# A change to a kernel

A Trainium2 kernel in raw Bass. Each change is traced through the code before it is run; then its result is given, and at the end why.

## The inputs

From the reference program:

~~~python
D_MODEL = 1024
BATCH = 1
SEQ = 512
DEPTH = 1
DEC_BATCH = 8
DEC_SEQ = 1
PAST_LEN = 4096
PAGE_SIZE = 128
CHUNK = 128
A_HEADS = 8
A_HEAD_DIM = D_MODEL // A_HEADS
A_WIDTH = A_HEADS * A_HEAD_DIM
B_HEAD_DIM = 64
B_HEADS = D_MODEL // B_HEAD_DIM
B_WIDTH = B_HEADS * B_HEAD_DIM
W_LORA = 64
A_LORA = 64
G_LORA = 128
SHIFT_WIDTH = 3 * B_WIDTH + W_LORA + A_LORA + G_LORA
OFF_U = 0
OFF_V = A_WIDTH
OFF_SHIFT = 2 * A_WIDTH
OFF_GATE_A = OFF_SHIFT + SHIFT_WIDTH
OFF_GATE_B = OFF_GATE_A + D_MODEL
IN_COLS = OFF_GATE_B + D_MODEL
N_GROUPS = 4
EXPERTS_PER_GROUP = 8
N_EXPERTS = N_GROUPS * EXPERTS_PER_GROUP
TOP_K = 2
D_EXPERT = 256
RMS_EPS = 1e-6
LN_EPS = 1e-5
GN_EPS = 64e-5
kernel_name = 'hybrid_sgu_rwkv7_hmoe_step'
~~~

The reference program's inputs, by name, type and shape:

~~~text
x_prompt: float32 [1, 512, 1024]
x_sample: float32 [8, 1, 1024]
state_wkv: float32 [1, 8, 16, 64, 64]
state_shift: float32 [1, 8, 3328]
norm_mix_w: float32 [1, 1024]
w_in: float32 [1, 1024, 7424]
sgu_ln_w: float32 [1, 8, 128]
sgu_ln_b: float32 [1, 8, 128]
sgu_w_s: float32 [1, 8, 128, 128]
sgu_b: float32 [1, 8, 128]
rwkv_mu: float32 [1, 3328]
w_lora_up: float32 [1, 64, 1024]
w_bias: float32 [1, 1024]
a_lora_up: float32 [1, 64, 1024]
a_bias: float32 [1, 1024]
g_lora_up: float32 [1, 128, 1024]
k_k: float32 [1, 1024]
k_a: float32 [1, 1024]
r_k: float32 [1, 16, 64]
lnx_w: float32 [1, 16, 64]
lnx_b: float32 [1, 16, 64]
proj_a: float32 [1, 1024, 1024]
proj_b: float32 [1, 1024, 1024]
w_out: float32 [1, 1024, 1024]
norm_ffn_w: float32 [1, 1024]
router_group: float32 [1, 1024, 4]
router_group_bias: float32 [1, 4]
router_expert: float32 [1, 1024, 32]
router_expert_bias: float32 [1, 32]
moe_w_gate: float32 [1, 32, 1024, 256]
moe_w_up: float32 [1, 32, 1024, 256]
moe_w_down: float32 [1, 32, 256, 1024]
norm_final_w: float32 [1024]
~~~

## The kernel

This version passes the check below. Parts that the changes do not touch are left out, as marked.

~~~python
import math
from contextlib import ExitStack
import concourse.bass as bass
from concourse import mybir
F32 = mybir.dt.float32
I32 = mybir.dt.int32
ALU = mybir.AluOpType
ACT = mybir.ActivationFunctionType
AX = mybir.AxisListType
P = 128
D = 1024
NK = D // P
TP = 512
TS = 8
T = TP + TS
TH = T // 2
NT = TP // P
HD = 64
NP = D // P
CH = 64
NC = TP // CH
G = 2
GP = NP // G
# ... lines 24 to 31 left out
NG = 4
# ... lines 33 to 43 left out
class Steps:
    def __init__(self, eng, sem, base=0):
        self.eng, self.sem, self.n, self.base = eng, sem, 0, base
    def did(self, ins):
        ins.then_inc(self.sem, 1)
        self.n += 1
    def wait(self):
        self.eng.wait_ge(self.sem, self.base + self.n)
# ... lines 52 to 61 left out
        step.did(eng.scalar_tensor_tensor(out=t, in0=t, scalar=-0.5, in1=x, op0=ALU.mult, op1=ALU.mult))
        step.wait()
        step.did(eng.scalar_tensor_tensor(out=y, in0=t, scalar=1.5, in1=y, op0=ALU.add, op1=ALU.mult))
# ... lines 65 to 67 left out
def split(ap):
    return ap.rearrange("p (a t) -> p a t", a=2)
def vec(m, name):
    start, rows = VEC[name]
    return m.vecs[:, start:start + rows]
def open_phase(nc):
    ctx, sems = ExitStack(), []
    def sem(name):
        sems.append(nc.alloc_semaphore(name))
        return sems[-1]
    def close():
        nc.clear_and_free_semaphores(sems)
        nc.all_engine_barrier()
# ... lines 81 to 94 stand in the diff
    step.did(eng.memset(m.causal[:, :], 1.0))
    select(m.ident[:, :], ALU.not_equal, 0, [[-1, P]], 1, 1.0)
    step.wait()
    eng.sem_inc(s_ident, 1)
    step.wait()
    step.did(eng.memset(m.headones[0:HD, 0:HD], 1.0))
    step.did(eng.memset(m.headones[HD:P, HD:P], 1.0))
    select(m.below[:, :], ALU.is_gt, 0, [[1, P]], -1, 0.0)
    for half in range(2):
        rows = m.causal[HD * half:HD * (half + 1), :]
        select(rows[:, 0:CH], ALU.is_gt, 0, [[1, CH]], -1, 0.0)
        select(rows[:, CH:P], ALU.is_ge, 0, [[1, CH]], -1, 0.0)
    for n, b in enumerate((1,) + LEVELS):
        odd = wide[:, n, :].rearrange("p (a two b) -> p a two b", two=2, b=b)[:, :, 1, :]
        step.wait()
        step.did(eng.memset(odd, 1.0))
# ... lines 111 to 124 stand in the diff
    ctx, sb, ps, sem = open_phase(nc)
    with ctx:
        x = sb("x_tok", [P, NT + 1, D])
        sq = sb("x_sq", [P, D])
        rows = sb("vec_rows", [P, P])
        shift_rows = sb("shift_rows", [TS, SHIFT])
        ms = sb("x_ms", [P, NT + 1])
# ... lines 132 to 138 stand in the diff
        s_x = [sem(f"t_x{j}") for j in range(NT + 1)]
        s_vec, s_shift, s_sq, s_ms, s_rstd, s_scaled, s_xt, s_xe, s_zero = \
            (sem("t_" + n) for n in ("vec", "shift", "sq", "ms", "rstd", "scaled", "xt", "xe", "zero"))
        s_vt, s_ve, s_st, s_se = (sem("t_" + n) for n in ("vt", "ve", "st", "se"))
        s_ident, s_const = sem("t_ident"), sem("t_const")
# ... lines 144 to 150 stand in the diff
                eng.dma_start(x[:, j, :], a["x_prompt"][0, j * P:(j + 1) * P, :]).then_inc(s_x[j], 16)
            eng.dma_start(x[0:TS, NT, :], a["x_sample"][:, 0, :]).then_inc(s_x[NT], 16)
        @block.scalar
        def _(eng):
            for name, (start, n) in VEC.items():
                ap = m.flat[name]
                eng.dma_start(rows[start:start + n, :], ap.rearrange("(r c) -> r c", c=P)).then_inc(s_vec, 16)
            eng.dma_start(shift_rows[:, :], a["state_shift"][0]).then_inc(s_shift, 16)
            eng.wait_ge(s_zero, 1)
            for j in range(NT + 1):
                n = P if j < NT else TS
                eng.wait_ge(s_x[j], 16)
# ... lines 163 to 166 left out
        def _(eng):
# ... lines 168 to 170 left out
            eng.wait_ge(s_st, 1)
# ... lines 172 to 175 left out
            rsqrt(eng, Steps(eng, s_rstd), rstd[:, :], ms[:, :], half[:, :])
# ... lines 177 to 180 left out
            for j in range(NT + 1):
                n = P if j < NT else TS
                for h in range(2):
                    eng.wait_ge(s_xt, 2 * j + h + 1)
                    w = vec(m, "norm_mix_w")[:, 4 * h:4 * h + 4].unsqueeze(2).to_broadcast([P, 4, n])
# ... lines 186 to 188 left out
        def _(eng):
            eng.wait_ge(s_ident, 1)
            eng.wait_ge(s_vec, 16 * len(VEC))
            eng.transpose(psv[:, 0:NVEC], rows[0:NVEC, :], m.ident[0:NVEC, 0:NVEC]).then_inc(s_vt, 1)
            eng.wait_ge(s_shift, 16)
            for c in range(NSH):
                last = eng.transpose(pss[:, c * TS:(c + 1) * TS], shift_rows[:, c * P:(c + 1) * P], m.ident[0:TS, 0:TS])
            last.then_inc(s_st, 1)
            for j in range(NT + 1):
                n = P if j < NT else TS
                eng.wait_ge(s_scaled, j + 1)
                for h in range(2):
                    if j >= 2:
                        eng.wait_ge(s_xe, 2 * (j - 2) + h + 1)
                    for k in range(4):
                        kk = 4 * h + k
                        last = eng.transpose(psx[:, 2 * (j % 2) + h, k * n:(k + 1) * n], x[0:n, j, kk * P:(kk + 1) * P],
                                             m.ident[0:n, 0:n])
# ... lines 207 to 211 left out
    step.did(eng.scalar_tensor_tensor(out=out, in0=diff[:, :], scalar=mu, in1=cols[:, 1:T + 1],
                                      op0=ALU.mult, op1=ALU.add))
# ... lines 214 to 222 left out
def phase_lora_inputs(nc, m, a):
    ctx, sb, ps, sem = open_phase(nc)
    with ctx:
# ... lines 226 to 234 left out
        s_w = [sem("l_w0"), sem("l_w1")]
# ... lines 236 to 238 left out
        def _(eng):
            for n in range(2):
                at = OFF_SHIFT + 3 * D + n * P
                eng.dma_start(w[:, n], w_cols(a["w_in"], slice(at, at + P))).then_inc(s_w[n], 16)
# ... lines 243 to 249 left out
        def _(eng):
            for n in range(2):
                eng.wait_ge(s_w[n], 16)
                project(eng, psp[:, n], w[:, n], m.xT).then_inc(s_p, 1)
            eng.wait_ge(s_wm, 1)
            for h in range(NP):
                last = eng.transpose(psw[:, h // 4, (h % 4) * P:(h % 4 + 1) * P], ws[:, h, :], m.ident[:, :])
# ... lines 257 to 260 left out
        def _(eng):
            for n in range(2):
                eng.wait_ge(s_p, n + 1)
                eng.activation(split(cols[:, n, 1:T + 1]), halves(psp[:, n]), ACT.Copy).then_inc(s_e, 1)
            eng.wait_ge(s_xs, 1)
            eng.activation(m.lora_in[0:HD, :], xs[0:HD, 0, :], ACT.Tanh)
            eng.activation(m.lora_in[HD:P, :], xs[HD:P, 0, :], ACT.Copy)
# ... lines 268 to 270 left out
        def _(eng):
            step = Steps(eng, s_step)
# ... lines 273 to 290 left out
def phase_rkv(nc, m, a):
    ctx, sb, ps, sem = open_phase(nc)
    with ctx:
# ... lines 294 to 304 left out
        carry = sb("rk_carry", [P, NC, CH + 1])
# ... lines 306 to 308 left out
        s_w = [sem("r_w0"), sem("r_w1")]
# ... lines 310 to 317 left out
        def _(eng):
            def load(slot, pair):
                for j in range(3):
                    eng.dma_start(w[:, slot, j], w_cols(a["w_in"], bass.ds(pair * P + (OFF_SHIFT + j * D), P)))\
                       .then_inc(s_w[slot], 16)
                eng.dma_start(lw[0:HD, slot, :], a["w_lora_up"][0, :, bass.ds(pair * P, P)]).then_inc(s_w[slot], 16)
                eng.dma_start(lw[HD:P, slot, :], a["a_lora_up"][0, :, bass.ds(pair * P, P)]).then_inc(s_w[slot], 16)
# ... lines 325 to 331 left out
        def _(eng):
            with eng.Fori(0, NP // 2) as i:
                for h in range(2):
# ... lines 335 to 344 left out
                    eng.wait_ge(s_w[h], i * 80 + 80)
# ... lines 346 to 363 left out
        def _(eng):
            eng.sem_inc(s_cols, 2)
            with eng.Fori(0, NP // 2) as i:
                for h in range(2):
                    def copy_cols(j):
                        eng.wait_ge(s_proj, i * 6 + (3 * h + j + 1))
                        eng.wait_ge(used[j], i * 2 + h + 1)
                        eng.activation(split(cols[j][:, 1:T + 1]), halves(psp[(3 * h + j) % 2]), ACT.Copy).then_inc(s_cols, 1)
# ... lines 372 to 389 left out
        def _(eng):
            step = Steps(eng, s_step)
            for c in cols:
                step.did(eng.memset(c[:, 0:1], 0.0))
            step.did(eng.memset(m.cum[:, :, :].rearrange("p n (c t) -> p n c t", t=CH + 1)[:, :, :, 0:1], 0.0))
# ... lines 395 to 401 left out
            with eng.Fori(0, NP // 2) as i:
                body = Steps(eng, s_step, i * RKV_STEPS + first)
                for h in range(2):
# ... lines 405 to 417 left out
                    body.did(eng.tensor_scalar(at(m.cum).rearrange("p (c t) -> p c t", t=CH + 1)[:, :, 1:CH + 1],
                                               tw[:, 0:TP].rearrange("p (c t) -> p c t", t=CH),
# ... lines 420 to 453 left out
def phase_chunks(nc, m, a):
    ctx, sb, ps, sem = open_phase(nc)
    with ctx:
        pi = sb("ck_pi", [P, NP, CH])
        L = sb("ck_L", [P, NP, 2, P])
        bk = sb("ck_bk", [P, NP, P])
        bkt = sb("ck_bkt", [P, NP, P])
        wv = sb("ck_wv", [P, NP, 2, HD])
        mbs = [sb(f"ck_mb{n}", [P, NP, P]) for n in range(2)]
        nb = sb("ck_nb", [P, NP, CH])
        a1 = sb("ck_a1", [P, NP, CH])
        X = sb("ck_X", [P, NP, CH])
        Z = sb("ck_Z", [P, NP, CH])
        W = sb("ck_W", [P, NP, CH])
        rh = sb("ck_rh", [P, NP, HD])
        st = sb("ck_st", [P, NP, HD])
        sh = m.lora_in[0:3 * NSH, 0:3 * P].rearrange("r (n c) -> r n c", n=3)
        sto = bkt[0:HD]
        bank = [[ps(f"ck_b{g}{n}", [P, 512]) for n in range(4)] for g in range(G)]
        s_step, s_zero, s_px, s_pi, s_ar, s_bk, s_fin, s_sto, s_out = \
            (sem("k_" + n) for n in ("step", "zero", "px", "pi", "ar", "bk", "fin", "sto", "out"))
# ... lines 475 to 487 stand in the diff
        def b4(ap):
            return ap[:, 0:GP * P].rearrange("p (n c) -> p n c", c=P)
        def b64(ap, at=0):
            return ap[:, at:at + GP * HD].rearrange("p (n c) -> p n c", c=HD)
        lo, hi = slice(0, HD), slice(HD, P)
        def own_blocks(eng, out, weights, moving, g):
            for n in range(GP):
                p = g * GP + n
# ... lines 496 to 501 stand in the diff
            return m.cum[:, :, c * (CH + 1) + first:c * (CH + 1) + last]
        def a_r_rows(eng, c, rows, which):
            at = tokens(c)
            eng.tensor_tensor(L[rows, :, which, 0:CH], m.kk[rows, :, at], running(c, 0, CH)[rows], ALU.mult).then_inc(s_ar, 1)
            eng.tensor_tensor(L[rows, :, which, CH:P], m.r[rows, :, at], running(c, 1, CH + 1)[rows], ALU.mult)\
               .then_inc(s_ar, 1)
        def b_k_rows(eng, c, rows):
            at = tokens(c)
            others = hi if rows == lo else lo
            eng.tensor_tensor(bk[rows, :, rows], m.br[rows, :, at], pi[rows, :, :], ALU.mult).then_inc(s_bk, 1)
            eng.tensor_tensor(bk[rows, :, others], m.k[rows, :, at], pi[rows, :, :], ALU.mult).then_inc(s_bk, 1)
        @block.tensor
        def _(eng):
            def scores(c, g):
                b = bank[g]
                eng.wait_ge(s_ar, c * 4 + 4)
                eng.wait_ge(s_bk, c * 4 + 4)
                if c:
                    eng.wait_ge(s_rh_e[g], 2 * c)
                    eng.wait_ge(s_w_e[g], c * NL)
                for n in range(GP):
                    p = g * GP + n
                    for rows, which in ((lo, 0), (hi, 1)):
                        eng.matmul(b4(b[0])[rows, n, :], bk[rows, p, rows], L[rows, p, which, :], start=True, stop=True)
                    for rows, others, which in ((lo, hi, 0), (hi, lo, 1)):
                        last = eng.matmul(b4(b[1])[others, n, :], bk[rows, p, others], L[rows, p, which, :],
                                          start=True, stop=True)
                last.then_inc(s_eo[g], 1)
            def turn_n(c, g):
                eng.wait_ge(s_nb[g], c + 1)
                eng.wait_ge(s_mb[g], c + 1)
                for n in range(GP):
                    for rows in (lo, hi):
                        last = eng.matmul(b64(bank[g][0])[rows, n, :], nb[rows, g * GP + n, :], m.ident[rows, rows],
                                          start=True, stop=True)
                last.then_inc(s_nt[g], 1)
            def turn_bk_v(c, g):
                b = bank[g]
                if c:
                    eng.wait_ge(s_st[g], c)
                    eng.wait_ge(s_y_e[g], c)
                elif g == 1:
                    eng.wait_ge(s_sh_e, 1)
                    eng.wait_ge(s_sv_e, 1)
# ... lines 546 to 556 stand in the diff
                    if lv == 0:
                        eng.wait_ge(s_a1[g], c + 1)
# ... lines 559 to 576 stand in the diff
                for n in range(GP):
                    p = g * GP + n
                    eng.matmul(b64(b[0])[lo, n, :], L[:, p, 0, 0:CH], wv[:, p, 0, :], start=True, stop=True)
                    eng.matmul(b64(b[0])[hi, n, :], L[:, p, 1, 0:CH], wv[:, p, 1, :], start=True, stop=True)
                for n in range(GP):
                    p = g * GP + n
                    eng.matmul(b64(b[0], GP * HD)[lo, n, :], wv[:, p, 0, :], L[:, p, 0, CH:P], start=True, stop=True)
                    last = eng.matmul(b64(b[0], GP * HD)[hi, n, :], wv[:, p, 1, :], L[:, p, 1, CH:P], start=True, stop=True)
# ... lines 585 to 591 stand in the diff
                eng.wait_ge(s_u_e[g], c * 2 + 2)
                for n in range(GP):
                    p = g * GP + n
                    eng.matmul(b64(b[2])[lo, n, :], bkt[:, p, 0:HD], wv[:, p, 0, :], start=True, stop=True)
                    last = eng.matmul(b64(b[2])[hi, n, :], bkt[:, p, HD:P], wv[:, p, 1, :], start=True, stop=True)
                last.then_inc(s_s[g], 1)
                mb = mbs[c % 2]
                for n in range(GP):
                    p = g * GP + n
                    eng.matmul(b64(b[3])[lo, n, :], wv[lo, p, 0, :], mb[lo, p, CH:P], start=True, stop=True)
                    last = eng.matmul(b64(b[3])[hi, n, :], wv[hi, p, 1, :], mb[hi, p, CH:P], start=True, stop=True)
                last.then_inc(s_y[g], 1)
            for n in range(3):
                last = eng.transpose(bank[1][2][0:3 * NSH, n * P:(n + 1) * P],
                                     m.shift_last[:, 3 * n:3 * n + 3, :].rearrange("p t c -> p (t c)"), m.ident[:, :])
# ... lines 607 to 610 left out
            for n in range(6):
                for rows in (lo, hi):
                    last = eng.matmul(bank[1][3][rows, n * HD:(n + 1) * HD],
                                      W[rows, n, :], m.ident[rows, rows], start=True, stop=True)
            last.then_inc(s_sv, 1)
            for c in range(NC):
                for g in range(G):
                    turn_n(c, g)
                for g in range(G):
# ... lines 620 to 622 left out
                for g in range(G):
                    old_state(c, g)
                for lv in range(2, NL):
                    level(c, lv)
                if c + 1 < NC:
                    scores(c + 1, 0)
                for g in range(G):
# ... lines 630 to 632 left out
                for g in range(G):
                    new_state(c, g)
            for g in range(G):
                eng.wait_ge(s_st[g], NC)
                for n in range(GP):
                    last = eng.transpose(b4(bank[g][2])[0:HD, n, :], st[:, g * GP + n, :], m.ident[:, :])
                last.then_inc(s_fin, 1)
        @block.scalar
        def _(eng):
            def exponentials(c):
                eng.wait_ge(s_bk, c * 4)
                eng.activation(pi[:, :, :], running(c, 1, CH + 1), ACT.Exp, scale=-1.0).then_inc(s_pi, 1)
                eng.wait_ge(s_pi, c + 1)
                eng.activation(running(c, 0, CH + 1), running(c, 0, CH + 1), ACT.Exp).then_inc(s_px, 1)
            exponentials(0)
            eng.activation(W[:, 1, :].rearrange("p (b n) -> p b n", b=TS), m.lw_sample[:, :, :].rearrange("p n b -> p b n"),
                           ACT.Exp).then_inc(s_lw, 1)
            for n, t in ((0, m.r), (2, m.k), (3, m.v), (4, m.kk), (5, m.br)):
                eng.activation(W[:, n, :].rearrange("p (b n) -> p b n", b=TS), t[:, :, TP:T].rearrange("p n b -> p b n"),
                               ACT.Copy).then_inc(s_lw, 1)
            eng.wait_ge(s_sh, 1)
            eng.activation(sh[:, :, :], bank[1][2][0:3 * NSH, 0:3 * P].rearrange("r (n c) -> r n c", n=3), ACT.Copy)\
               .then_inc(s_sh_e, 1)
            eng.wait_ge(s_sv, 1)
            eng.activation(m.sv[:, :, :], bank[1][3][:, 0:6 * HD].rearrange("p (n j) -> p n j", n=6), ACT.Copy)\
               .then_inc(s_sv_e, 1)
            for c in range(NC):
                for g in range(G):
                    eng.wait_ge(s_nt[g], c + 1)
                    eng.activation(a1[:, grp(g), :], b64(bank[g][0]), ACT.Copy).then_inc(s_a1[g], 1)
                for g in range(G):
                    if c:
                        eng.wait_ge(s_st[g], c)
                        eng.wait_ge(s_y[g], c)
                        eng.activation(wv[lo, grp(g), 0, :], st[lo, grp(g), :], ACT.Copy).then_inc(s_s0[g], 1)
# ... lines 668 to 683 stand in the diff
                        for g in range(G):
                            eng.wait_ge(s_rhs[g], c + 1)
                            eng.activation(rh[:, grp(g), :], b64(bank[g][0]), ACT.Copy).then_inc(s_rh_e[g], 1)
                            eng.activation(m.r[:, grp(g), tokens(c)], b64(bank[g][0], GP * HD), ACT.Copy).then_inc(s_rh_e[g], 1)
                for g in range(G):
                    eng.wait_ge(s_u[g], c + 1)
                    eng.activation(wv[lo, grp(g), 0, :], b64(bank[g][2])[lo], ACT.Copy).then_inc(s_u_e[g], 1)
            for g in range(G):
                eng.wait_ge(s_fin, g + 1)
                eng.activation(sto[:, grp(g), :], b4(bank[g][2])[0:HD], ACT.Copy).then_inc(s_sto, 1)
        @block.vector
        def _(eng):
            step = Steps(eng, s_step)
            def masked_n(c, g):
                eng.wait_ge(s_eo[g], c + 1)
                eng.tensor_tensor(mbs[c % 2][:, grp(g), :], b4(bank[g][0]),
                                  m.causal[:, :].unsqueeze(1).to_broadcast([P, GP, P]), ALU.mult).then_inc(s_mb[g], 1)
            def masked_k(c, g, rows, which):
                mask = m.causal[:, :].unsqueeze(1).to_broadcast([P, GP, P])
                eng.wait_ge(s_eo[g], c + 1)
                eng.tensor_tensor(L[rows, grp(g), which, :], b4(bank[g][1])[rows], mask[rows], ALU.mult).then_inc(s_lk[g], 1)
            def corrected(c, g):
                eng.wait_ge(s_u[g], c + 1)
                eng.tensor_copy(wv[hi, grp(g), 1, :], b64(bank[g][2])[hi]).then_inc(s_u_e[g], 1)
            def new_state(c, g):
                eng.wait_ge(s_s[g], c + 1)
                if c:
                    eng.wait_ge(s_s0[g], c * 2 + 2)
                step.did(eng.tensor_tensor(st[:, grp(g), :], b64(bank[g][2]), st[:, grp(g), :], ALU.add))
                step.wait()
                eng.tensor_tensor(st[:, grp(g), :], st[:, grp(g), :],
                                  running(c, CH, CH + 1)[:, grp(g), :].to_broadcast([P, GP, HD]), ALU.mult).then_inc(s_st[g], 1)
                y = m.r[:, grp(g), tokens(c)]
                eng.wait_ge(s_y[g], c + 1)
                eng.wait_ge(s_rh_e[g], c * 2 + 2)
                eng.tensor_tensor(y, b64(bank[g][3]), y, ALU.add).then_inc(s_y_e[g], 1)
            eng.wait_ge(s_pi, 1)
            b_k_rows(eng, 0, lo)
            eng.wait_ge(s_px, 1)
            a_r_rows(eng, 0, lo, 0)
            a_r_rows(eng, 0, hi, 1)
            for g in range(G):
                masked_n(0, g)
            for g in range(G):
                masked_k(0, g, hi, 0)
# ... lines 729 to 738 stand in the diff
                    for g in range(G):
                        eng.wait_ge(s_w[g], c * NL + lv + 1)
                        eng.tensor_tensor(W[:, grp(g), :], b64(bank[g][1]),
                                          m.levels[:, lv + 1, :].unsqueeze(1).to_broadcast([P, GP, CH]), ALU.mult)\
                           .then_inc(s_w_e[g], 1)
                    if lv == 2 and c + 1 < NC:
                        eng.wait_ge(s_px, c + 2)
                        eng.wait_ge(s_rhs[0], c + 1)
                        eng.wait_ge(s_rhs[1], c + 1)
                        a_r_rows(eng, c + 1, lo, 0)
                if c + 1 < NC:
                    masked_n(c + 1, 0)
                    masked_k(c + 1, 0, hi, 0)
                for g in range(G):
                    corrected(c, g)
                if c + 1 < NC:
                    masked_k(c + 1, 0, lo, 1)
                    masked_n(c + 1, 1)
                for g in range(G):
                    new_state(c, g)
                if c + 1 < NC:
                    masked_k(c + 1, 1, hi, 0)
                    masked_k(c + 1, 1, lo, 1)
        @block.gpsimd
        def _(eng):
            def with_diagonal(c, g):
                eng.wait_ge(s_mb[g], c + 1)
                eng.tensor_tensor(nb[:, grp(g), :], mbs[c % 2][:, grp(g), 0:CH],
                                  m.ident2[:, :].unsqueeze(1).to_broadcast([P, GP, CH]), ALU.add).then_inc(s_nb[g], 1)
                eng.wait_ge(s_nb[g], c + 1)
                if c:
                    eng.wait_ge(s_u[g], c)
                eng.tensor_tensor(X[:, grp(g), :], nb[:, grp(g), :],
                                  m.levels[:, 0, :].unsqueeze(1).to_broadcast([P, GP, CH]), ALU.mult).then_inc(s_x1[g], 1)
            eng.memset(st[:, :, :], 0.0).then_inc(s_zero, 1)
            eng.memset(wv[:, :, :, :], 0.0).then_inc(s_zero, 1)
            eng.wait_ge(s_zero, 2)
            for g in range(G):
                eng.sem_inc(s_s0[g], 2)
            eng.wait_ge(s_pi, 1)
            b_k_rows(eng, 0, hi)
            for g in range(G):
                with_diagonal(0, g)
            for c in range(NC - 1):
                eng.wait_ge(s_pi, c + 2)
                eng.wait_ge(s_tb[0], c + 1)
                eng.wait_ge(s_tb[1], c + 1)
                for rows in (lo, hi):
                    b_k_rows(eng, c + 1, rows)
                eng.wait_ge(s_px, c + 2)
                eng.wait_ge(s_rhs[0], c + 1)
                eng.wait_ge(s_rhs[1], c + 1)
                a_r_rows(eng, c + 1, hi, 1)
                for g in range(G):
                    with_diagonal(c + 1, g)
                eng.wait_ge(s_x1[1], c + 2)
                for g in range(G):
                    eng.wait_ge(s_st[g], c + 1)
                    eng.wait_ge(s_y[g], c + 1)
                    eng.tensor_copy(wv[hi, grp(g), 1, :], st[hi, grp(g), :]).then_inc(s_s0[g], 1)
        @block.sync
        def _(eng):
# ... lines 801 to 808 left out
            eng.wait_ge(s_sto, G)
# ... lines 810 to 812 left out
def phase_gating(nc, m, a):
    ctx, sb, ps, sem = open_phase(nc)
    with ctx:
# ... lines 816 to 823 left out
        st = sb("uv_st", [P, NT + 1, 6])
# ... lines 825 to 857 left out
        def _(eng):
# ... lines 859 to 862 left out
            def turn_v(h):
                eng.wait_ge(s_gv, h + 2)
                eng.wait_ge(s_ve, h + 1)
                for c in range(NT):
                    eng.transpose(pst[:, c * P:(c + 1) * P], gv[:, c * P:(c + 1) * P], m.ident[:, :])
                eng.transpose(psx[0:TS, 0:P], gv[:, TP:T], m.ident[:, :]).then_inc(s_t, 1)
# ... lines 869 to 871 left out
            def spatial(h):
# ... lines 873 to 876 left out
                eng.transpose(psw[:, 0:TS], vn[0:TS, NT, :], m.ident[0:TS, 0:TS]).then_inc(s_sp, 1)
# ... lines 878 to 899 left out
        def _(eng):
# ... lines 901 to 905 left out
            with eng.Fori(0, NP // 2) as i:
                body = Steps(eng, s_step, i * GATING_STEPS)
                for x in range(2):
# ... lines 909 to 911 left out
                    for c in range(NT + 1):
                        n = P if c < NT else TS
                        src = pst[:, c * P:(c + 1) * P] if c < NT else psx[0:TS, 0:P]
                        body.did(eng.bn_stats(st[0:n, c, :], src))
                    body.wait()
                    eng.memset(pause[:, :], 0.0)
                    for c in range(NT + 1):
                        n = P if c < NT else TS
                        body.did(eng.bn_aggr(mv[0:n, c, :], st[0:n, c, :]))
# ... lines 921 to 934 left out
                    body.did(eng.tensor_tensor(vn[:, 0:NT, :], vn[:, 0:NT, :],
                                               lnw[:, hs].unsqueeze(1).to_broadcast([P, NT, P]), ALU.mult))
# ... lines 937 to 939 left out
                    eng.tensor_tensor(vn[:, 0:NT, :], vn[:, 0:NT, :],
                                      lnb[:, hs].unsqueeze(1).to_broadcast([P, NT, P]), ALU.add).then_inc(s_vn, 1)
# ... lines 942 to 944 left out
                    body.did(eng.tensor_tensor(gate[:, 0:TP].rearrange("p (c t) -> p c t", t=P),
                                               pss[:, :].rearrange("p (c t) -> p c t", t=P),
                                               sbias[:, hs].unsqueeze(1).to_broadcast([P, NT, P]), ALU.add))
# ... lines 948 to 959 left out
def phase_merge(nc, m, a):
    ctx, sb, ps, sem = open_phase(nc)
    with ctx:
# ... lines 963 to 989 left out
        over_i = lambda x: x.unsqueeze(1).to_broadcast(full)
        over_j = lambda x: x.unsqueeze(2).to_broadcast(full)
        y_sample = m.r[:, :, TP:T]
        lo, hi = slice(0, HD), slice(HD, P)
# ... lines 994 to 1018 left out
        def _(eng):
# ... lines 1020 to 1025 left out
            for n in range(2 * NP):
# ... lines 1027 to 1038 left out
                if n == 5:
                    eng.wait_ge(s_ys, 1)
                    for rows in (lo, hi):
                        last = eng.matmul(psn[0][rows, 0:HD], ys[rows, :], m.ident[rows, rows], start=True, stop=True)
# ... lines 1043 to 1062 left out
        def _(eng):
            for n in range(2 * NP):
# ... lines 1065 to 1073 left out
                for p in pairs(n):
                    eng.wait_ge(s_l, p + 1)
                    eng.activation(split(og[:, p, :]), halves(psl), ACT.Copy).then_inc(s_og, 1)
# ... lines 1077 to 1092 left out
        def _(eng):
            step = Steps(eng, s_step)
# ... lines 1095 to 1097 left out
            def state(c):
# ... lines 1099 to 1102 left out
                if c == 1:
                    do(eng.tensor_reduce(sa[:, :], T1, AX.X, ALU.add))
                if c == 2:
                    do(eng.tensor_tensor(T1, m.S[:, :, :], over_i(wr[:, :]), ALU.mult))
                if c == 3:
                    do(eng.tensor_reduce(ys[:, :], T1, AX.X, ALU.add))
                if c == 4:
                    step.did(eng.tensor_tensor(dots[:, 0, :], b, r, ALU.mult))
                    do(eng.tensor_tensor(dots[:, 1, :], k, r, ALU.mult))
                    do(eng.tensor_reduce(dot[:, :], dots[:, :, :], AX.X, ALU.add))
# ... lines 1113 to 1124 left out
            for n in range(2 * NP):
# ... lines 1126 to 1140 left out
                if n == 7:
# ... lines 1142 to 1145 left out
                    do(eng.tensor_tensor(y_sample, y_sample, vec(m, "lnx_w").unsqueeze(2).to_broadcast(row), ALU.mult))
                    do(eng.tensor_tensor(y_sample, y_sample, m.bonus[:, :, TP:T], ALU.add))
                    do(eng.tensor_tensor(y_sample, y_sample, vec(m, "lnx_b").unsqueeze(2).to_broadcast(row), ALU.add))
# ... lines 1149 to 1170 left out
        def _(eng):
            eng.wait_ge(s_ybs, 1)
            step = Steps(eng, s_pool)
# ... lines 1174 to 1190 left out
def phase_tail(nc, m, a):
    ctx, sb, ps, sem = open_phase(nc)
    NTT = NT + 1
    NL = NG + NE
    with ctx:
# ... lines 1196 to 1275 left out
        s_x = [sem(f"o_in{j}") for j in range(NTT)]
        s_tok = [sem(f"o_tok{j}") for j in range(NTT)]
        s_keep = [sem(f"o_keep{j}") for j in range(NTT)]
        (s_w, s_o, s_os, s_lo, s_x2, s_sq, s_ms, s_xn, s_t1, s_t2, s_ts, s_te, s_te2, s_tes, s_r, s_lg, s_rts, s_zero,
         s_step) = (sem("o_" + n) for n in ("w", "o", "os", "lo", "x2", "sq", "ms", "xn", "t1", "t2", "ts", "te", "te2",
                                            "tes", "r", "lg", "rts", "zero", "step"))
        s_io, s_mb, s_rank, s_slot, s_tot, s_listed, s_need, s_over, s_listed_x, s_d, s_e, s_exp, s_passes = \
            (sem("g_" + n) for n in ("io", "mb", "rank", "slot", "tot", "listed", "need", "over", "listed_x", "d", "e",
                                     "exp", "passes"))
        s_in = [sem(f"e_x{n}") for n in range(2)]
        s_y = [sem(f"e_y{n}") for n in range(2)]
# ... lines 1287 to 1306 left out
        def _(eng):
            eng.dma_start(w_parts[1], a["w_out"][0, NK // 2 * P:D].rearrange("(k p) c -> p k c", p=P)).then_inc(s_w, 16)
            for j in range(NT):
                eng.dma_start(x2w[:, j, :], a["x_prompt"][0, j * P:(j + 1) * P, :]).then_inc(s_x[j], 16)
            eng.dma_start(x2s[0:TS, :], a["x_sample"][:, 0, :]).then_inc(s_x[NT], 16)
# ... lines 1312 to 1349 left out
            eng.wait_ge(s_y[0], n * 16 + NE // 2 * 16)
            eng.wait_ge(s_y[1], NE // 2 * 16)
# ... lines 1352 to 1363 left out
        def _(eng):
# ... lines 1365 to 1377 left out
            def scatter(x, rows):
                eng.indirect_dma_start(out=m.d_y2, out_offset=bass.IndirectOffsetOnAxis(ap=rows, axis=0),
                                       in_=yo[:, x, :], in_offset=None, bounds_check=4 * PITCH - 1, oob_is_err=False)\
                   .then_inc(s_y[x], 16)
# ... lines 1382 to 1415 left out
        def _(eng):
# ... lines 1417 to 1478 left out
            eng.wait_ge(s_w, 16)
# ... lines 1480 to 1496 left out
            eng.wait_ge(s_mb, 1)
# ... lines 1498 to 1506 left out
            eng.wait_ge(s_mb, 2)
# ... lines 1508 to 1513 left out
            eng.wait_ge(s_mb, 3)
# ... lines 1515 to 1533 left out
            def turn_h(out):
                eng.transpose(psh[:, 0:P], sg[:, out, :], m.ident[:, :]).then_inc(s_ht, 1)
# ... lines 1536 to 1594 left out
            def kept(ps2, j):
                for h in range(2):
                    eng.matmul(ps2[:, h, :], m.ident[:, :], fx[:, j, h * 512:(h + 1) * 512], start=True, stop=False,
# ... lines 1598 to 1613 left out
        def _(eng):
# ... lines 1615 to 1625 left out
            def evacuate(j, half, s_from, s_to):
# ... lines 1627 to 1629 left out
                eng.activation(xnT[:, j % 2, 4 * half:4 * half + 4, :], psT[:, half, :].rearrange("p (k t) -> p k t", t=P),
                               ACT.Copy).then_inc(s_to, 1)
# ... lines 1632 to 1654 left out
            def rows(at):
                eng.activation(xgT[:, at, 0:4, :], psT[:, 0, :].rearrange("p (k s) -> p k s", s=P), ACT.Copy).then_inc(s_xgT, 1)
            def silu(out, scale):
                eng.activation(sg[:, out, :], psg[out][:, 0:P], ACT.Silu, scale=scale).then_inc(s_sg, 1)
            def hidden(out):
                eng.activation(hT[:, out, :, :], psh[:, 0:P].rearrange("p (k s) -> p k s", s=CAP), ACT.Copy).then_inc(s_hte, 1)
# ... lines 1661 to 1701 left out
        def _(eng):
            step = Steps(eng, s_step)
# ... lines 1704 to 1708 left out
            def add(j):
                eng.wait_ge(s_x[j], 16)
# ... lines 1711 to 1733 left out
            def choose(group):
# ... lines 1735 to 1737 left out
                for j in group:
                    n = size[j]
                    eng.scalar_tensor_tensor(out=logits[0:n, at[j], :], in0=psr[0:n, j * NL:(j + 1) * NL],
# ... lines 1741 to 1744 left out
                w32, b4, b32, most = trial[:, 0:count, :], q4[:, 0:count, :], marks[:, 0:count, :], mx[:, 0:count]
                def pick(src, best, order_of, scratch, width, out, op):
                    full = [P, count, width]
                    do(eng.tensor_reduce(best, src, AX.X, ALU.max))
# ... lines 1749 to 1751 left out
                    else:
                        do(eng.tensor_tensor(scratch, src, best.unsqueeze(2).to_broadcast(full), ALU.is_ge))
                        do(eng.tensor_tensor(scratch, scratch, order_of.unsqueeze(1).to_broadcast(full), ALU.mult))
                    do(eng.tensor_reduce(most, scratch, AX.X, ALU.max))
                    do(eng.tensor_tensor(out, scratch, most.unsqueeze(2).to_broadcast(full), op))
                pick(lg[:, :, 0:NG], pg[:, here], pr[:, NE - NG:NE], b4, NG, b4, ALU.is_lt)
                by_group = lambda ap: ap.rearrange("p t (g e) -> p t g e", g=NG)
                for n in range(count):
                    step.did(eng.scalar_tensor_tensor(
                        out=w32[:, n, :].rearrange("p (g e) -> p g e", g=NG), in0=b4[:, n, :].unsqueeze(2).to_broadcast([P, NG, EG]),
                        scalar=-3e38, in1=lg[:, n, NG:NL].rearrange("p (g e) -> p g e", g=NG), op0=ALU.mult, op1=ALU.add))
# ... lines 1763 to 1766 left out
                eng.tensor_tensor(member[:, here, :], oh[:, 0, here, :], oh[:, 1, here, :], ALU.add).then_inc(s_mb, 1)
                for c in range(2):
                    step.did(eng.tensor_tensor(at_list[:, here, c, 0:NE], oh[:, c, here, :],
                                               val[:, c, here].unsqueeze(2).to_broadcast([P, count, NE]), ALU.mult))
                for i in range(first, first + count):
                    step.did(eng.tensor_scalar(at_list[:, i, :, NE:2 * NE], oh[:, :, i, :], rstd[:, i:i + 1], None, ALU.mult))
            def place(first, last):
# ... lines 1774 to 1778 left out
                do(eng.tensor_reduce(rk[:, :, there].rearrange("p c t -> p t c"), mine[:, 0:count, :, :], AX.X, ALU.add))
                full = [P, 2, CAP]
                for i in range(first, last):
                    last_one = eng.tensor_tensor(at_slot[:, i, :, :], slots.unsqueeze(1).to_broadcast(full),
                                                 rk[:, :, i].unsqueeze(2).to_broadcast(full), ALU.is_equal)
# ... lines 1784 to 1788 left out
            eng.tensor_tensor(m.rt[:, :, :], m.rt[:, :, :], vec(m, "norm_ffn_w").unsqueeze(2).to_broadcast([P, NK, NL]),
# ... lines 1790 to 1824 left out
            eng.tensor_tensor(gx[:, :, :], logits[:, :, 0:NG], pg[:, :].unsqueeze(2).to_broadcast([P, NTT, NG]), ALU.subtract)\
# ... lines 1826 to 1841 left out
            def result_block(k):
                eng.wait_ge(s_down, k + 1)
                if k >= 2:
                    eng.wait_ge(s_y[k % 2], 16 * (k // 2))
# ... lines 1846 to 1848 left out
            def weights():
                eng.wait_ge(s_exp, 2)
                do(eng.tensor_reduce(pg[:, :], gx[:, :, :], AX.X, ALU.add))
# ... lines 1852 to 1854 left out
            def extras():
# ... lines 1856 to 1861 left out
                do(eng.tensor_tensor(past, end[:, :].unsqueeze(1).to_broadcast([P, EXTRA, NE]),
                                     nth[:, :].unsqueeze(2).to_broadcast([P, EXTRA, NE]), ALU.is_le))
                do(eng.tensor_reduce(owner[:, :], past, AX.X, ALU.add))
# ... lines 1865 to 1867 left out
            def overflow_lists():
# ... lines 1869 to 1872 left out
                do(eng.tensor_tensor(work, oh[:, :, :, :], late[:, :].unsqueeze(1).unsqueeze(1).to_broadcast([P, 2, NTT, NE]), ALU.mult))
                do(eng.tensor_reduce(lates[:, :, :], work, AX.X, ALU.add))
# ... lines 1875 to 1880 left out
                do(eng.tensor_tensor(flags, nth[:, :].unsqueeze(1).unsqueeze(1).to_broadcast(lists16),
                                     lates[:, :, :].unsqueeze(3).to_broadcast(lists16), ALU.is_equal))
                do(eng.tensor_tensor(at_list_x[:, :, :, 0:EXTRA], flags, val[:, :, :].unsqueeze(3).to_broadcast(lists16), ALU.mult))
                for c in range(2):
                    do(eng.tensor_tensor(flags[:, c], flags[:, c], rstd[:, :].unsqueeze(2).to_broadcast([P, NTT, EXTRA]), ALU.mult))
                slots64 = [P, 2, NTT, CAP]
                do(eng.tensor_tensor(at_slot_x, slots.unsqueeze(1).unsqueeze(1).to_broadcast(slots64),
                                     spot[:, :, :].unsqueeze(3).to_broadcast(slots64), ALU.is_equal))
# ... lines 1889 to 1917 left out
            for d, j in enumerate((0, 2)):
                for c in range(2):
                    step.did(eng.tensor_scalar(diag[:, d, c, :], m.ident[:, :], m.weight[:, c, at[j]:at[j] + 1], None, ALU.mult))
# ... lines 1921 to 1923 left out
            with eng.Fori(0, n) as q:
# ... lines 1925 to 1930 left out
                eng.wait_ge(s_y[0], q * 16 + NE // 2 * 16)
# ... lines 1932 to 1978 left out
def build(nc, a):
# ... lines 1980 to 1988 left out
    whole, sb = scope()
    with whole:
# ... lines 1991 to 1993 left out
        m.s_rt = whole.enter_context(nc.semaphore("s_rt"))
        m.s_w_out = whole.enter_context(nc.semaphore("s_w_out"))
        m.s_gate_up = [whole.enter_context(nc.semaphore(f"s_gate_up{x}")) for x in range(SLOTS)]
        m.s_down = [whole.enter_context(nc.semaphore(f"s_down{x}")) for x in range(SLOTS)]
        m.ident, m.below, m.ones = (sb(n, [P, P]) for n in ("ident", "below", "ones"))
        m.vecs = sb("vecs", [P, NVEC])
        m.weight = sb("weight", [P, 2, NT + 1])
        m.passes = sb("passes", [P, 2], I32)
        m.block_expert = sb("block_expert", [P, EXTRA], I32)
        wide = m.wide = [sb(n, [P, NK * T]) for n in ("xT", "bonus_all", "r_all")]
        m.xT, m.bonus, m.r = (t.rearrange("p (k t) -> p k t", t=T) for t in wide)
        m.wgu = [t[:, 0:NK * 2 * DE].rearrange("p (n k f) -> p n k f", n=2, f=DE) for t in wide]
# ... lines 2006 to 2012 stand in the diff
            m.half_bias = sb("half_bias", [P, 2, NP])
            m.lw_sample = sb("lw_sample", [P, NP, TS])
            m.lora_in = sb("lora_in", [P, T])
            m.gate_in = sb("gate_in", [P, T])
            m.sv = sb("sv", [P, 6, HD])
            m.wst = sb("wst", [P, NP, P])
            m.w00 = sb("w00", [P, NP])
            rwkv, sb = scope()
            with rwkv:
                m.k, m.kk, m.br, m.v = (sb(n + "_all", [P, NP, T]) for n in ("k", "kk", "br", "v"))
                m.cum = sb("cum_all", [P, NP, NC * (CH + 1)])
                phase_tokens(nc, m, a)
                phase_lora_inputs(nc, m, a)
# ... lines 2026 to 2030 left out
            m.S = mixer.enter_context(nc.sbuf_tensor("S", [P, HD, HD], F32))
# ... lines 2032 to 2043 left out
        late, sb = scope()
# ... lines 2045 to 2065 left out
~~~

## The check

Each version is built for the chip and then run in the instruction-level simulator with its race detector on. The run must end, and the outputs must be finite and agree with the reference within bounds. A version can fail by a data race, a semaphore race, a deadlock, NaN or inf, wrong values, a read of memory that it has not written, or a refusal by the build. The simulator fills memory that was never written with NaN and refuses most reads of bytes that still belong to an earlier tile.

## Change 1, to the kernel above

~~~diff
--- before.py
+++ after.py
@@ -81,14 +81,13 @@
     ctx.callback(close)
     return ctx, (lambda n, s, d=F32: ctx.enter_context(nc.sbuf_tensor(n, s, d))), \
         (lambda n, s, d=F32: ctx.enter_context(nc.psum_tensor(n, s, d))), sem
-def constants(eng, m, step, s_ident, wide, wide1t):
+def constants(eng, m, step, s_ident, wide):
     def select(view, op, base, pattern, cm, fill):
         step.wait()
         step.did(eng.affine_select(out=view, in_=view, compare_op=op, fill=fill, base=base,
                                    pattern=pattern, channel_multiplier=cm))
     step.did(eng.memset(m.ident[:, :], 0.0))
     step.did(eng.memset(wide[:, :, :], 0.0))
-    step.did(eng.memset(wide1t[:, :], 0.0))
     step.did(eng.memset(m.headones[:, :], 0.0))
     step.did(eng.memset(m.below[:, :], 1.0))
     step.did(eng.memset(m.ones[:, :], 1.0))
@@ -111,14 +110,10 @@
         select(odd, ALU.is_ge, 0, [[-2 * b, P // (2 * b)], [0, b]], 1, 0.0)
         select(odd, ALU.is_ge, b - 1, [[2 * b, P // (2 * b)], [0, b]], -1, 0.0)
         select(wide[:, n, :], ALU.not_equal, 0, [[-1, P]], 1, 1.0)
-    even = wide1t[:, :].rearrange("p (a two) -> p a two", two=2)[:, :, 0]
-    select(even, ALU.not_equal, -1, [[-2, P // 2]], 1, 1.0)
-    select(wide1t[:, :], ALU.not_equal, 0, [[-1, P]], 1, 1.0)
     step.wait()
     for half in range(2):
         own = slice(HD * half, HD * (half + 1))
         step.did(eng.tensor_copy(m.levels[own, :, :], wide[own, :, own]))
-        step.did(eng.tensor_copy(m.level1t[own, :], wide1t[own, own]))
         step.did(eng.tensor_copy(m.ident2[own, :], m.ident[own, own]))
     step.wait()
 def phase_tokens(nc, m, a):
@@ -132,7 +127,6 @@
         rstd = sb("x_rstd", [P, NT + 1])
         half = sb("x_half", [P, NT + 1])
         wide = sb("wide_levels", [P, 1 + len(LEVELS), P])
-        wide1t = sb("wide_level1t", [P, P])
         psx = ps("ps_x", [P, 4, 512])
         psv = ps("ps_v", [P, 512])
         pss = ps("ps_s", [P, 512])
@@ -144,7 +138,7 @@
         block = ctx.enter_context(nc.Block())
         @block.gpsimd
         def _(eng):
-            constants(eng, m, Steps(eng, s_const), s_ident, wide, wide1t)
+            constants(eng, m, Steps(eng, s_const), s_ident, wide)
         @block.sync
         def _(eng):
             for j in range(NT):
@@ -475,13 +469,12 @@
         s_lw, s_sv, s_sh, s_sv_e, s_sh_e = (sem("k_" + n) for n in ("lw", "sv", "sh", "sv_e", "sh_e"))
         def pair_sems(name):
             return [sem(f"k_{name}{g}") for g in range(G)]
-        s_eo, s_tb, s_nt, s_w, s_xz, s_rhs, s_u, s_y, s_s = \
-            (pair_sems(n) for n in ("eo", "tb", "nt", "w", "xz", "rhs", "u", "y", "s"))
-        s_mb, s_lk, s_nb, s_tb_e, s_a1, s_x1, s_z1, s_w_e, s_xz_e, s_rh_e, s_u_e, s_y_e, s_st, s_s0 = \
-            (pair_sems(n) for n in ("mb", "lk", "nb", "tb_e", "a1", "x1", "z1", "w_e", "xz_e", "rh_e", "u_e", "y_e",
-                                    "st", "s0"))
+        s_eo, s_tb, s_nt, s_w, s_x, s_z, s_rhs, s_u, s_y, s_s = \
+            (pair_sems(n) for n in ("eo", "tb", "nt", "w", "x", "z", "rhs", "u", "y", "s"))
+        s_mb, s_lk, s_nb, s_bkt, s_v_e, s_a1, s_x1, s_z1, s_w_e, s_x_e, s_z_e, s_rh_e, s_u_e, s_y_e, s_st, s_s0 = \
+            (pair_sems(n) for n in ("mb", "lk", "nb", "bkt", "v_e", "a1", "x1", "z1", "w_e", "x_e", "z_e", "rh_e", "u_e",
+                                    "y_e", "st", "s0"))
         NL = len(LEVELS)
-        NX = 2 * NL - 1
         block = ctx.enter_context(nc.Block())
         def grp(g):
             return slice(g * GP, (g + 1) * GP)
@@ -496,6 +489,10 @@
                 for rows in (lo, hi):
                     last = eng.matmul(out[rows, n, :], weights[rows, p, :], moving[rows, p, :], start=True, stop=True)
             return last
+        def heads(g):
+            for n in range(GP):
+                for own, other in ((lo, hi), (hi, lo)):
+                    yield n, g * GP + n, own, other
         def tokens(c):
             return slice(c * CH, (c + 1) * CH)
         def running(c, first, last):
@@ -546,11 +543,12 @@
                 for n in range(GP):
                     p = g * GP + n
                     eng.transpose(b4(b[2])[:, n, :], bk[:, p, :], m.ident[:, :])
-                for n in range(GP):
-                    p = g * GP + n
-                    for rows, others in ((lo, hi), (hi, lo)):
-                        last = eng.matmul(b64(b[3])[others, n, :], m.v[rows, p, tokens(c)], m.ident[rows, rows],
-                                          start=True, stop=True)
+                for n, p, own, other in heads(g):
+                    eng.matmul(b64(b[3])[other, n, :], m.v[own, p, tokens(c)], m.ident[own, own], start=True, stop=True)
+                eng.wait_ge(s_x1[g], c + 1)
+                for n, p, own, other in heads(g):
+                    last = eng.matmul(b64(b[3], GP * CH)[other, n, :], X[own, p, :], m.ident[own, own],
+                                      start=True, stop=True)
                 last.then_inc(s_tb[g], 1)
             def level(c, lv):
                 for g in range(G):
@@ -559,18 +557,26 @@
                         eng.wait_ge(s_x1[g], c + 1)
                         eng.wait_ge(s_lk[g], 2 * c + 2)
                     else:
-                        eng.wait_ge(s_xz_e[g], c * NX + 2 * lv - 1)
-                    own_blocks(eng, b64(bank[g][1]), a1, X, g).then_inc(s_w[g], 1)
+                        eng.wait_ge(s_x_e[g], c * NL + lv)
+                    for n, p, own, other in heads(g):
+                        last = eng.matmul(b64(bank[g][1])[other, n, :], a1[own, p, :], X[own, p, :], start=True, stop=True)
+                    last.then_inc(s_w[g], 1)
                 for g in range(G):
                     if lv == 0:
                         eng.wait_ge(s_z1[g], c + 1)
-                        eng.wait_ge(s_tb_e[g], c * 3 + 3)
+                        eng.wait_ge(s_bkt[g], c + 1)
+                        eng.wait_ge(s_v_e[g], c * 2 + 2)
                     else:
-                        eng.wait_ge(s_xz_e[g], c * NX + 2 * lv)
+                        eng.wait_ge(s_z_e[g], c * (NL - 1) + lv)
                     eng.wait_ge(s_w_e[g], c * NL + lv + 1)
-                    own_blocks(eng, b64(bank[g][2]), Z, W, g).then_inc(s_xz[g], 1)
+                    for n, p, own, other in heads(g):
+                        new_x = eng.matmul(b64(bank[g][2])[own, n, :], Z[other, p, :], W[other, p, :], start=True, stop=True)
+                        if lv < NL - 1:
+                            new_z = eng.matmul(b64(bank[g][3])[other, n, :], W[other, p, :], Z[other, p, :],
+                                               start=True, stop=True)
+                    new_x.then_inc(s_x[g], 1)
                     if lv < NL - 1:
-                        own_blocks(eng, b64(bank[g][3]), W, Z, g).then_inc(s_xz[g], 1)
+                        new_z.then_inc(s_z[g], 1)
             def old_state(c, g):
                 b = bank[g]
                 eng.wait_ge(s_s0[g], c * 2 + 2)
@@ -585,7 +591,7 @@
                 last.then_inc(s_rhs[g], 1)
             def corrected(c, g):
                 eng.wait_ge(s_rh_e[g], c * 2 + 2)
-                eng.wait_ge(s_xz_e[g], c * NX + NX)
+                eng.wait_ge(s_x_e[g], c * NL + NL)
                 own_blocks(eng, b64(bank[g][2]), X, rh, g).then_inc(s_u[g], 1)
             def new_state(c, g):
                 b = bank[g]
@@ -668,16 +674,19 @@
                 for g in range(G):
                     b = bank[g]
                     eng.wait_ge(s_tb[g], c + 1)
-                    eng.activation(bkt[:, grp(g), :], b4(b[2]), ACT.Copy).then_inc(s_tb_e[g], 1)
-                    eng.activation(wv[hi, grp(g), 0, :], b64(b[3])[hi], ACT.Copy).then_inc(s_tb_e[g], 1)
-                    eng.activation(wv[lo, grp(g), 1, :], b64(b[3])[lo], ACT.Copy).then_inc(s_tb_e[g], 1)
+                    eng.activation(bkt[:, grp(g), :], b4(b[2]), ACT.Copy).then_inc(s_bkt[g], 1)
+                    if g == 1:
+                        eng.activation(Z[:, grp(g), :], b64(b[3], GP * CH), ACT.Copy).then_inc(s_z1[g], 1)
+                        eng.activation(wv[hi, grp(g), 0, :], b64(b[3])[hi], ACT.Copy).then_inc(s_v_e[g], 1)
+                        eng.activation(wv[lo, grp(g), 1, :], b64(b[3])[lo], ACT.Copy).then_inc(s_v_e[g], 1)
                 for lv in range(NL):
                     for g in range(G):
-                        eng.wait_ge(s_xz[g], c * NX + 2 * lv + 1)
-                        eng.activation(X[:, grp(g), :], b64(bank[g][2]), ACT.Copy).then_inc(s_xz_e[g], 1)
-                        if lv < NL - 1:
-                            eng.wait_ge(s_xz[g], c * NX + 2 * lv + 2)
-                            eng.activation(Z[:, grp(g), :], b64(bank[g][3]), ACT.Copy).then_inc(s_xz_e[g], 1)
+                        eng.wait_ge(s_x[g], c * NL + lv + 1)
+                        eng.activation(X[:, grp(g), :], b64(bank[g][2]), ACT.Copy).then_inc(s_x_e[g], 1)
+                    if lv < NL - 1:
+                        for g in range(G):
+                            eng.wait_ge(s_z[g], c * (NL - 1) + lv + 1)
+                            eng.activation(Z[:, grp(g), :], b64(bank[g][3]), ACT.Copy).then_inc(s_z_e[g], 1)
                     if lv == 0 and c + 1 < NC:
                         exponentials(c + 1)
                     if lv == 1:
@@ -729,10 +738,10 @@
                 masked_k(0, g, lo, 1)
             eng.wait_ge(s_zero, 2)
             for c in range(NC):
-                for g in range(G):
-                    eng.wait_ge(s_a1[g], c + 1)
-                    eng.tensor_tensor(Z[:, grp(g), :], a1[:, grp(g), :],
-                                      m.level1t[:, :].unsqueeze(1).to_broadcast([P, GP, CH]), ALU.mult).then_inc(s_z1[g], 1)
+                eng.wait_ge(s_tb[0], c + 1)
+                eng.tensor_copy(Z[:, grp(0), :], b64(bank[0][3], GP * CH)).then_inc(s_z1[0], 1)
+                eng.tensor_copy(wv[hi, grp(0), 0, :], b64(bank[0][3])[hi]).then_inc(s_v_e[0], 1)
+                eng.tensor_copy(wv[lo, grp(0), 1, :], b64(bank[0][3])[lo]).then_inc(s_v_e[0], 1)
                 for lv in range(NL):
                     if lv == 0 and c == 0:
                         eng.wait_ge(s_sv, 1)
@@ -2006,7 +2015,7 @@
         mixer, sb = scope()
         with mixer:
             m.headones, m.causal = (sb(n, [P, P]) for n in ("headones", "causal"))
-            m.ident2, m.level1t = (sb(n, [P, CH]) for n in ("ident2", "level1t"))
+            m.ident2 = sb("ident2", [P, CH])
             m.levels = sb("levels", [P, 1 + len(LEVELS), CH])
             m.shift_prev = sb("shift_prev", [P, NSH, TS])
             m.shift_last = sb("shift_last", [P, TS + 1, NSH])
~~~

### Trace

1. The diff, hunk by hunk.
- `constants`, `phase_tokens`, `build`: `wide1t` and `level1t` go, and `ident2` is allocated alone.
- Semaphores: `s_xz` becomes `s_x`, `s_z`; `s_tb_e` becomes `s_bkt`, `s_v_e`; `s_xz_e` becomes `s_x_e`, `s_z_e`; `NX` goes.
- `heads(g)` is added.
- `turn_bk_v`: a wait on `s_x1` and transposes of X into columns 256:512 of `bank[g][3]`.
- `level`: W goes to the other half, and new X and new Z interleave.
- `corrected`: the wait becomes `c*NL+NL`.
- Scalar: `s_bkt` for both groups; Z and v copies only for g=1; all X copies, then all Z copies.
- Vector: Z and v copies for g=0 replace the `level1t` product.

2. Names. The call `constants(eng, m, Steps(eng, s_const), s_ident, wide)` matches the new signature. The closing `step.wait()` before the half copies stays. Every printed use of `wide1t`, `level1t`, `s_xz`, `s_tb_e` and `NX` is gone; some lines of the phase are left out. SBUF use shrinks. `pair_sems` now makes 52 semaphores instead of 46, and 14 others in the phase bring it to 66, against the 256 on the core, of which some are reserved.

3. Do shapes and bank bytes fit? GP=4 and CH=64, so `b64(b[3], GP*CH)` covers columns 256:512 of a 512-column fp32 tile, exactly one 2 KiB bank. v holds 0:256. Z[:, grp] is [128,4,64], the shape of the source. The X transposes write `other` for both lo and hi, so all 128 partitions are written before the copy. Each matmul is a single start/stop product, so clearing bank bits with start harms no open sum.

4. Is the algebra kept when heads swap halves? At level 0, Z[other] = X[own] transposed. a1 holds N transposed, so `a1[own]`, `X[own]` gives N X in `other`. The mask there is `m.levels[other]`. Levels are copied from `wide[own,:,own]`, and the patterns repeat every 2b rows; a chunk is 64 rows, so both halves hold the same mask provided 2b is at most 64, as blocks inside a 64-chunk require. W lands in `other`. new X = Z^T W = X W, in `own`. new Z = W^T Z = (X W)^T, in `other`. Thus Z remains X transposed at every level. `corrected` uses only X with `own_blocks`, and X is in `own`. Values hold.

5. Counts. X copies per chunk: NL, Z copies: NL-1. At c=0, lv=1 the PE waits `s_x_e` ≥ 1 and `s_z_e` ≥ 1, which the level-0 copies supply. At lv=NL-1 the Z wait is (c+1)(NL-1), the full count, and no new Z is made. At c=1, lv=0 Scalar waits `s_x` ≥ NL+1 and `s_z` ≥ NL, the first of the second chunk. `corrected` asks (c+1)NL. `s_bkt` is one per chunk, `s_v_e` two. For NC=8 the last chunk asks `s_v_e` ≥ 16. Each semaphore of a pair has one incrementing engine: g=0 of `s_z1`, `s_v_e` is Vector, g=1 is Scalar. No count is met by a foreign increment.

6. Does the X transpose read X too early or too late? `with_diagonal(c,g)` writes X after `s_u[g] ≥ c` and increments `s_x1`; the PE waits `c+1`. X is next overwritten by Scalar after `s_x`, a later PE matmul. The Trainium skill's tensor page says matmuls complete in program order, so the transpose has read X by then. GpSimd overwrites `bk` after `s_tb`, now attached to the last transpose, later than the `bk` and v reads.

7. Can Vector's Z write for g=0 race with Scalar's Z copies of the previous chunk? The last Scalar write at lv=NL-2 raises `s_z_e`; the PE waits for it at lv=NL-1, later completes `turn_bk_v` and raises `s_tb[0]`, on which Vector waits. The last reader of Z, new X at lv=NL-1, is also before it on the PE. The chain orders both. Dropping the `s_a1` wait leaves nothing open, since Vector no longer reads a1 and the PE waits `s_a1` itself at lv 0.

8. wv. GpSimd's memset precedes Vector's writes by `s_zero ≥ 2`, and Scalar's g=1 writes by `s_x1` then `s_tb[1]`. Readers of the old v, `new_state(c-1)`, precede `s_tb` on the PE. Scalar's `wv[lo,...,0]` and GpSimd's `wv[hi,...,1]` are other blocks. The new readers wait for v through `s_v_e ≥ 2c+2` in level 0 of both groups; `old_state` follows the early levels, as the printed `range(2, NL)` after it indicates.

9. Interleaving new X and new Z: `new_x.then_inc` sits on the last X matmul while one new Z matmul is still to run. Scalar then reads bank 2 and the PE writes bank 3: no shared bank. X is not read by new Z. Z is overwritten only after `s_z`, which follows every reader of Z. W is overwritten by Vector after the next level's `s_w`, behind new Z on the PE. All closed.

10. Bank sharing. At level 0 new Z overwrites columns 0:256 of bank 3, where v sits; `s_z1` and `s_v_e` show both copies finished. Scalar reads `bank[0][2]` while Vector reads `bank[0][3]`, different banks. Row tiles: in bank 2 the lo output always comes from hi rows and the reverse; in bank 3 new Z lo always comes from lo. In `turn_bk_v` v and X both go own to other. So no quadrant of a bank receives two row tiles without a semaphore between. `new_state` writes bank 3 after `s_z_e`, waited at lv=NL-1. At c=0, g=1 the `s_sv_e` wait still guards the sample copy in `bank[1][3]`.

11. Deadlock? At c=0 `turn_bk_v` needs `s_x1`; GpSimd runs `with_diagonal(0,g)` before its loop, needing `s_mb`, which Vector raises before its `s_tb[0]` wait. At c=4, `turn_bk_v` needs `s_st`, `s_y_e` ≥ 4, raised by Vector's `new_state(3)`, ahead of its wait at the top of chunk 4. `s_x1` ≥ 5 needs `s_u` ≥ 4, from `corrected(3)` on the PE, earlier. GpSimd's preceding `s_px ≥ 5` came from Scalar in level 0 of chunk 3. Within a level, the PE issues new X and new Z of both groups without waiting on that level's X or Z copy, so moving Z copies after both X copies closes no cycle. The last chunk has no next-chunk waits.

12. Weighing. The riskiest new access is the shared bank 3, with v, the first Z and then new Z in it; the level-0 waits on `s_z1` and `eng.wait_ge(s_v_e[g], c * 2 + 2)` close it. Vector's takeover of the Z and v copies is ordered through `s_tb[0]`. No fault was found in the printed lines, so the forecast is that the version passes.

Verdict before the run: it passes the check (chance of passing: 88 in 100).

### Result

The version passed the check.

## Why change 1 passed

A near version failed with a data race:

~~~text
PsumBankConflict: PSUM bank conflict (core 0): Activation READ(ck_b03) and the earlier DVE READ(ck_b03) both use PSUM bank 3, partitions 64-95, and nothing orders them: the earlier instruction is DVE instruction #262 and engine Activation is only synchronized with DVE instructions through #257.
Prior Instruction I-5447 : DVE TensorCopy wait:S[k_tb0]>=1 out=[dt.float32@ck_Z_set:[[512, 128], [1, 256]]] in=[dt.float32@ck_b03_set+256:[[512, 128], [1, 256]]]  update:S[k_z10]++1
[cut]
~~~

From that version to this one (the hunks that bear on the fault; one other is left out):

~~~diff
--- before.py
+++ after.py
@@ -565,5 +565,6 @@
                     if lv == 0:
                         eng.wait_ge(s_z1[g], c + 1)
-                        eng.wait_ge(s_tb_e[g], c * 3 + 3)
+                        eng.wait_ge(s_bkt[g], c + 1)
+                        eng.wait_ge(s_v_e[g], c * 2 + 2)
                     else:
                         eng.wait_ge(s_z_e[g], c * (NL - 1) + lv)
@@ -674,7 +675,9 @@
                     b = bank[g]
                     eng.wait_ge(s_tb[g], c + 1)
-                    eng.activation(bkt[:, grp(g), :], b4(b[2]), ACT.Copy).then_inc(s_tb_e[g], 1)
-                    eng.activation(wv[hi, grp(g), 0, :], b64(b[3])[hi], ACT.Copy).then_inc(s_tb_e[g], 1)
-                    eng.activation(wv[lo, grp(g), 1, :], b64(b[3])[lo], ACT.Copy).then_inc(s_tb_e[g], 1)
+                    eng.activation(bkt[:, grp(g), :], b4(b[2]), ACT.Copy).then_inc(s_bkt[g], 1)
+                    if g == 1:
+                        eng.activation(Z[:, grp(g), :], b64(b[3], GP * CH), ACT.Copy).then_inc(s_z1[g], 1)
+                        eng.activation(wv[hi, grp(g), 0, :], b64(b[3])[hi], ACT.Copy).then_inc(s_v_e[g], 1)
+                        eng.activation(wv[lo, grp(g), 1, :], b64(b[3])[lo], ACT.Copy).then_inc(s_v_e[g], 1)
                 for lv in range(NL):
                     for g in range(G):
@@ -736,7 +739,8 @@
             eng.wait_ge(s_zero, 2)
             for c in range(NC):
-                for g in range(G):
-                    eng.wait_ge(s_tb[g], c + 1)
-                    eng.tensor_copy(Z[:, grp(g), :], b64(bank[g][3], GP * CH)).then_inc(s_z1[g], 1)
+                eng.wait_ge(s_tb[0], c + 1)
+                eng.tensor_copy(Z[:, grp(0), :], b64(bank[0][3], GP * CH)).then_inc(s_z1[0], 1)
+                eng.tensor_copy(wv[hi, grp(0), 0, :], b64(bank[0][3])[hi]).then_inc(s_v_e[0], 1)
+                eng.tensor_copy(wv[lo, grp(0), 1, :], b64(bank[0][3])[lo]).then_inc(s_v_e[0], 1)
                 for lv in range(NL):
                     if lv == 0 and c == 0:
~~~

Two engines reading one PSUM bank was the easiest break. `turn_bk_v` now puts v in columns 0:256 and transposed X in 256:512 of `bank[g][3]`, one 2 KiB bank. Reading columns apart does not help: the Trainium skill's PSUM page says a ScalarE read and a VectorE read in one bank and 32-partition quadrant collide, disjoint columns included. Message and page agree.

The near version let Vector copy Z from both groups' banks while Scalar copied v from them. Both waited only on `s_tb[g]`, and nothing ordered the two reads. The message names DVE #262 reading `ck_b03_set+256` after `S[k_tb0]>=1`, and an Activation READ of `ck_b03` in partitions 64-95, likely `b64(b[3])[hi]` for `wv[hi, grp(g), 0, :]`.

Here each bank has one reading engine at this stage. Vector makes all three copies from `bank[0][3]`; `if g == 1:` keeps Scalar's three to `bank[1][3]`, while for g=0 Scalar reads only `b[2]`. The PE's later write of new Z to bank 3 is held by `eng.wait_ge(s_z1[g], c + 1)` and `eng.wait_ge(s_v_e[g], c * 2 + 2)`; v copies are two per chunk, so 16 at c=7. Each of these semaphores is raised by one engine per group.

On a chip. No chip run of this version is shown, and a pass in the simulator leaves that open.

The trace in hindsight. The forecast was right. Step 10 decided it: "Scalar reads `bank[0][2]` while Vector reads `bank[0][3]`, different banks"; steps 7 and 8 order the moved copies.

Step 10, "in bank 2 the lo output always comes from hi rows", is false: `own_blocks(eng, b64(bank[g][2]), X, rh, g)` writes lo from lo; `s_x_e` at `c * NL + NL` stands between. Step 5, "Each semaphore of a pair has one incrementing engine", is false: `s_u_e[g]` is raised by Scalar and Vector, `s_s0[g]` by GpSimd and Scalar. It holds for `s_z1` and `s_v_e`. Step 9, "Z is overwritten only after `s_z`, which follows every reader of Z", fails at lv=NL-1: new X reads Z there with no `s_z` after it, and `s_tb[g]` orders the next write of Z, as step 7 says for g=0.

Step 4's mask repeat rests on the left-out `LEVELS`; the pass settles its values in the simulator.

To carry over. When a change packs a second product into a PSUM bank, or moves an evacuation to another engine, list every engine reading that bank in that stage: two unordered readers conflict by bank and quadrant even at disjoint columns.
